# A change to a kernel

A Trainium2 kernel in raw Bass. Each change is traced through the code before it is run; then its result is given, and at the end why.

## The inputs

From the reference program:

~~~python
D_MODEL = 1024
BATCH = 1
SEQ = 128
DEPTH = 1
DEC_BATCH = 1
DEC_SEQ = 512
PAST_LEN = 128
GRID_W = 64
N_HEADS = 8
N_KV_HEADS = 2
GROUP = N_HEADS // N_KV_HEADS
HEAD_DIM = 64
ATTN_WIDTH = N_HEADS * HEAD_DIM
KV_WIDTH = N_KV_HEADS * HEAD_DIM
WINDOW = 128
BLOCK = 128
ROPE_THETA = 10000.0
AXIS_DIM = HEAD_DIM // 2
AXIS_FREQS = AXIS_DIM // 2
CONV_CH = D_MODEL - ATTN_WIDTH
CONV_K = 31
CONV_PAD = CONV_K // 2
IN_WIDTH = ATTN_WIDTH + 2 * KV_WIDTH + 2 * CONV_CH
MIX_WIDTH = ATTN_WIDTH + CONV_CH
N_KEYS = 128
N_EXPERTS = N_KEYS * N_KEYS
PEER_HEADS = 8
PEER_QDIM = 256
PEER_HALF = PEER_QDIM // 2
PEER_TOPK = 16
PEER_TOKEN_BLOCK = 128
EPS = 1e-6
kernel_name = "hybrid_dit_swa_conformer_peer_step"
_drawn_inputs = setup_inputs
def setup_inputs(seed: int = 0) -> dict:
    key = jax.random.key(seed)
    ks = jax.random.split(key, 24)
    f = jnp.float32
    n = lambda k, shape, s: jax.random.normal(k, shape, f) * s
    return {
        "x_prompt": n(ks[0], (BATCH, SEQ, D_MODEL), 1.0),
        "x_sample": n(ks[1], (DEC_BATCH, DEC_SEQ, D_MODEL), 1.0),
        "cache_k": n(ks[2], (DEC_BATCH, DEPTH, PAST_LEN, N_KV_HEADS, HEAD_DIM), 1.0),
        "cache_v": n(ks[3], (DEC_BATCH, DEPTH, PAST_LEN, N_KV_HEADS, HEAD_DIM), 1.0),
        "c": n(ks[4], (DEC_BATCH, D_MODEL), 1.0),
        "c_ctx": n(ks[5], (D_MODEL,), 1.0),
        "norm1": 1.0 + n(ks[6], (DEPTH, D_MODEL), 0.01),
        "norm2": 1.0 + n(ks[7], (DEPTH, D_MODEL), 0.01),
        "w_ada": n(ks[8], (DEPTH, D_MODEL, 6 * D_MODEL), 0.5 * D_MODEL ** -0.5),
        "b_ada": n(ks[9], (DEPTH, 6 * D_MODEL), 0.02),
        "w_in": n(ks[10], (DEPTH, D_MODEL, IN_WIDTH), D_MODEL ** -0.5),
        "w_out": n(ks[11], (DEPTH, MIX_WIDTH, D_MODEL), MIX_WIDTH ** -0.5),
        "q_norm": 1.0 + n(ks[12], (DEPTH, HEAD_DIM), 0.01),
        "k_norm": 1.0 + n(ks[13], (DEPTH, HEAD_DIM), 0.01),
        "attn_sink": n(ks[14], (DEPTH, N_HEADS), 0.5),
        "conv_dw": n(ks[15], (DEPTH, CONV_K, CONV_CH), CONV_K ** -0.5),
        "conv_dw_b": n(ks[16], (DEPTH, CONV_CH), 0.02),
        "conv_ln_g": 1.0 + n(ks[17], (DEPTH, CONV_CH), 0.01),
        "conv_ln_b": n(ks[18], (DEPTH, CONV_CH), 0.02),
        "conv_pw": n(ks[19], (DEPTH, CONV_CH, CONV_CH), CONV_CH ** -0.5),
        "peer_wq": n(ks[20], (DEPTH, D_MODEL, PEER_HEADS * PEER_QDIM), D_MODEL ** -0.5),
        "peer_keys": n(ks[21], (DEPTH, PEER_HEADS, 2, N_KEYS, PEER_HALF), PEER_HALF ** -0.5),
        "peer_u": n(ks[22], (DEPTH, N_EXPERTS, D_MODEL), D_MODEL ** -0.5),
        "peer_v": n(ks[23], (DEPTH, N_EXPERTS, D_MODEL), 1.0),
    }
def setup_inputs(seed=0):
    import zlib
    import numpy as np
    out = dict(_drawn_inputs(seed))
    spreads = {}
    factors = {'cache_k': 3.197,
     'cache_v': 11.356,
     'norm1': 5.718,
     'norm2': 11.131,
     'q_norm': 8.0,
     'k_norm': 5.518,
     'attn_sink': 8.0,
     'conv_dw_b': 4.348,
     'conv_ln_g': 36.58,
     'conv_ln_b': 17.754}
    for name, (base, spread) in spreads.items():
        noise = np.random.default_rng([zlib.crc32(name.encode()), seed]).standard_normal(out[name].shape)
        drawn = base * np.exp(spread * noise) if base else spread * noise
        out[name] = __import__('jax').numpy.asarray(drawn.astype(out[name].dtype))
    for name, factor in factors.items():
        out[name] = (out[name] * factor).astype(out[name].dtype)
    return out
~~~

## The kernel

This version passes the check below. Parts that the changes do not touch are left out, as marked.

~~~python
from contextlib import ExitStack
import concourse.bass as bass
from concourse import mybir
F32 = mybir.dt.float32
F32R = mybir.dt.float32r
BF16 = mybir.dt.bfloat16
U32 = mybir.dt.uint32
ACT = mybir.ActivationFunctionType
ALU = mybir.AluOpType
AX_X = mybir.AxisListType.X
P = 128
D = 1024
DC = D // P
T_L, T_P = 512, 128
N = T_L + T_P
TILES = N // P
TP = TILES - 1
ORDER = (4, 3, 2, 1, 0)
N_GATHER = 2
N_DENSE = TILES - N_GATHER
ND = N_DENSE * P
HEADS, KV, HD = 8, 2, 64
QC = HEADS * HD // P
QK = QC + 1
CC = 4
TAPS, PAD = 31, 15
NY = T_L + PAD + T_P
YP = T_L + PAD
PH = 8
SB = 2 * PH
TOP = 16
SLOTS = PH * TOP
KEYS = 128
EPS = 1e-6
SCALE = HD ** -0.5
MASKED = -1e30
RUNS = [(0, 1, 16), (1, 1, 8), (2, 1, 5), (3, 1, 4), (4, 1, 3), (5, 3, 2), (8, 8, 1)]
CAND = sum(n * w for _, n, w in RUNS)
RING = 4
N_ADA1, N_IN, N_ADA2, N_PW, N_OUT, N_WQ, N_ADA3 = 16, 14, 24, 4, 8, 16, 8
S_ADA1, S_IN, S_PW, S_OUT, S_WQ, S_ADA3, S_END = 0, 16, 54, 58, 66, 82, 90
ADA_G = 4
N_MID = N_ADA2 // ADA_G
ADA_H = ADA_G // 2
N_HALF = N_ADA2 // ADA_H
IN_KINDS = [("a", 0), ("g", 0), ("a", 1), ("g", 1), ("k", 0), ("a", 2), ("g", 2), ("q", 1), ("q", 2), ("a", 3), ("g", 3), ("q", 3), ("q", 4), ("v", 0)]
QK_BLOCK = [b for b, (kind, _) in enumerate(IN_KINDS) if kind in "kq"]
SUM_AFTER = {0: 5, 1: 8, 2: 9}
SPREAD_IN = {6: 0, 9: 1, 10: 2}
TURN_IN = {7: 0, 10: 1, 11: 2}
def in_block(b):
    return S_IN + b + ADA_H * min(b, N_HALF)
def half_block(i):
    return in_block(i) + 1
V_NORM1, V_NORM2, V_BADA, V_COND, V_QG, V_KG, V_CW, V_CB, V_LG, V_LB, V_SINK = 0, 8, 16, 64, 80, 81, 82, 206, 210, 214, 218
V_END = V_SINK + HEADS
C_ID, C_SEL, C_ROT, C_MASK, C_IOTA, C_SUM, C_COS, C_SIN, C_END = 0, 128, 130, 258, 898, 1026, 1028, 1540, 2052
COLS = 32
M_SH1, M_SC1, M_G1, M_SH2, M_SC2, M_G2 = (8 * i for i in range(6))
GSTEPS = SLOTS // 16
NUMBER_STEPS = 2 + len(RUNS)
HEAD_STEPS = 2 * 5 * TILES + len(RUNS) + 5 * TILES + 2
GR = 4
GB = 16
JB = 8
STEPS = KEYS // JB
TG = 32
NG = ND // TG
QUAD = 4
# ... lines 70 to 82 left out
UNITS = attention_units()
N_UNITS = len(UNITS)
SQ_UNIT = 6
TAP_OPS = TAPS + 1
def build(nc, x_in, wblk, vecs, consts, kctx, vctx, keys, table, ublk, vtab, y_out, o_k, o_v):
    ctx = ExitStack()
    with ctx:
        def sb(name, shape, dt=F32):
            return ctx.enter_context(nc.sbuf_tensor(name, shape, dt))
        def sem(name):
            return ctx.enter_context(nc.semaphore(name))
        x = sb("x", [P, DC, N])
        vec = sb("vec", [P, V_END])
        con = sb("con", [P, C_END])
# ... lines 97 to 116 left out
        def view(c0, *shape):
            n = 1
            for k in shape:
                n *= k
            flat = slab[:, c0:c0 + n]
            names = "abcd"[:len(shape)]
            if len(shape) == 1:
                return flat
            return flat.rearrange(f"p ({' '.join(names)}) -> p {' '.join(names)}", **dict(zip(names, shape)))
# ... lines 126 to 130 left out
        GLW = PAD + T_L + PAD + T_P + PAD
# ... lines 132 to 150 left out
        scr = view(25344, 2, TILES, P)
        hit = view(13824, TILES, CAND, TOP)
        place = view(22784, TILES * TOP * CAND // 2).bitcast(BF16).rearrange("p (t n k) -> p t n k", t=TILES, n=CAND)
        cand, cand2, eid = view(17824, TILES, CAND), view(18080, TILES, CAND), view(35456, TILES, CAND)
        hit_last = view(35712, N_GATHER, CAND, TOP)
        half, half_last = view(22784, TILES, TOP, CAND // 2), view(37312, N_GATHER, TOP, CAND // 2)
        ex = view(18608, TILES, PH, TOP)
        count = view(19248, CAND * TOP // 2).bitcast(BF16).rearrange("p (n k) -> p n k", n=CAND)
        accs = (view(9216, 2, D), view(23552, 2, D))
        e1u, e2u = (view(33792 + n, ND).bitcast(U32) for n in (0, ND))
        gnT, away = view(34560, ND), view(34944, 4, KEYS)
        hot_a, hot_b = view(15360, 4, 4, P), view(17408, 4, 4, P)
        gbuf = view(19456, 2, KEYS, TG)
        uraw, vraw = view(5120, 2, 2, DC, P), view(19456, 2, 2, D)
        rows = view(11264, GR, 2 * D)
        gin = view(33792, 2, NG, QUAD * TG)
        wgt = view(36864, 4, ND)
        slab_at = nc.lookup_mloc(slab).addr
        def split(name, c0, shape):
            return nc.alloc_sbuf_tensor_at(name, shape, F32R, offset=slab_at + 4 * c0)
        whi, uhi, vhi = split("whi", 0, [P, 2, ND]), split("uhi", 768, [P, 2, DC, P]), split("vhi", 3072, [P, 2, D])
        ulo, vlo, wlo = split("ulo", 5120, [P, 4, DC, P]), split("vlo", 19456, [P, 4, D]), split("wlo", 36864, [P, 4, ND])
        hhi, hlo = split("hhi", 27648, [P, DC, ND]), split("hlo", 30720, [P, DC, ND])
        g_dram = nc.dram_tensor("g_dram", [KEYS // QUAD, P, NG, QUAD * TG], F32).ap()
        psum = ctx.enter_context(nc.psum_tensor("psum", [P, 8, 512], F32))
        def bank(b, n=1):
            return psum[:, b:b + n, :].rearrange("p a n -> p (a n)")
# ... lines 178 to 181 left out
        znorm = sem("znorm"); rd_set = sem("rd_set"); root_summed = sem("root_summed"); root_inverse = sem("root_inverse"); rooted = sem("rooted"); rot_done = sem("rot_done"); rot_read = sem("rot_read"); qk_ready = sem("qk_ready"); sc_done = sem("sc_done")
        sc_read = sem("sc_read"); mx_ready = sem("mx_ready"); ex_done = sem("ex_done"); p_ready = sem("p_ready"); tp_done = sem("tp_done")
        tp_read = sem("tp_read"); pv_done = sem("pv_done"); attn_ready = sem("attn_ready"); conv_step = sem("conv_step")
        centred = sem("centred"); yscaled = sem("yscaled"); y_ready = sem("y_ready"); sk_done = sem("sk_done"); sk_read = sem("sk_read")
        shifted = sem("shifted"); exped = sem("exped"); picked = sem("picked"); found = sem("found"); looked = sem("looked")
        ranked = sem("ranked"); folded = sem("folded"); number_step = sem("number_step"); valued = sem("valued"); h2_tp = sem("h2_tp")
        h2_tok = sem("h2_tok"); dve_step = sem("dve_step"); topk_step = sem("topk_step"); paced = sem("paced")
        paced_pool = sem("paced_pool"); by_slot = sem("by_slot"); slot_number = sem("slot_number"); slot_set = sem("slot_set"); tried = sem("tried"); dense_looked = sem("dense_looked"); halves_set = sem("halves_set")
        hot_a_set = sem("hot_a_set"); hot_b_set = sem("hot_b_set"); hot_c_set = sem("hot_c_set"); away_set = sem("away_set")
        g_made = sem("g_made"); g_first = sem("g_first"); g_laid = sem("g_laid"); hsplit = sem("hsplit"); uhi_set = sem("uhi_set"); ulo_set = sem("ulo_set")
        vhi_set = sem("vhi_set"); vlo_set = sem("vlo_set"); act_done = sem("act_done"); gel_set = sem("gel_set"); w_set = sem("w_set")
        whi_set = sem("whi_set"); wlo_set = sem("wlo_set"); out_done = sem("out_done"); row_used = sem("row_used")
        ix_copied = sem("ix_copied"); dots = sem("dots"); gelued = sem("gelued"); coef = sem("coef"); acc_set = sem("acc_set")
        summed = sem("summed"); evacuated = sem("evacuated"); fin_tp = sem("fin_tp"); fin_read = sem("fin_read"); stored = sem("stored")
        kv_stored = sem("kv_stored")
        lead_in = [sem(f"lead_in{i}") for i in range(N_ADA1)]
        ring_in = [sem(f"ring_in{i}") for i in range(RING)]
        u_in, v_in, g_in, g_out = ([sem(f"{n}{i}") for i in range(2)] for n in ("u_in", "v_in", "g_in", "g_out"))
        row_in = [sem(f"row_in{i}") for i in range(GR)]
        block = ctx.enter_context(nc.Block())
        def V(col, n=1):
            return vec[:, col:col + n]
        ident = con[:, C_ID:C_ID + P]
        lin, stat = (bank(0, 2), bank(2, 2)), bank(4, 2)
        def g_group(b):
            per = P // TG
            return ORDER[N_GATHER + b // per] * per + b % per
        def token_of(b):
            return g_group(b * 4 // TG) * TG + b * 4 % TG
        def hot_a_split(b):
            return 1 if b % 4 == 3 else 2
        def final_src(k):
            return accs[k][:, 0, :] if k < N_GATHER else rows[:, k - N_GATHER, 0:D]
        @block.sync
        def _(sp):
            def load(blk, n):
                def one(j, i=None):
                    at = blk + j
                    src = wblk[at] if i is None else wblk[bass.ds(i * RING + at, 1)].rearrange("a p c n -> (a p) c n")
                    sp.wait_ge(blk_done, at - RING + 1 if i is None else i * RING + (at - RING + 1))
                    sp.dma_start(ring[:, at % RING], src).then_inc(ring_in[at % RING], 16)
                whole = n // RING
                with sp.Fori(0, whole) as i:
                    for j in range(RING):
                        one(j, i)
                for j in range(whole * RING, n):
                    one(j)
            sp.dma_start(vec[:], vecs).then_inc(ld_vec, 16)
            sp.dma_start(lead[0], wblk[0]).then_inc(lead_in[0], 16)
            sp.dma_start(x[:], x_in).then_inc(ld_x, 16)
            sp.dma_start(con[:, 0:C_ROT], consts[:, 0:C_ROT]).then_inc(ld_sel, 16)
            for j in range(1, N_ADA1):
                sp.dma_start(lead[j], wblk[j]).then_inc(lead_in[j], 16)
# ... lines 235 to 243 left out
            def u_pair(b, r):
                sp.dma_start(uraw[:, b].rearrange("p two c n -> p (two c n)"), ublk[r].rearrange("a p n -> (a p) n")).then_inc(u_in[b], 16)
            def v_pair(b, r):
                sp.dma_start(vraw[:, b].rearrange("p two n -> p (two n)"), vv[r].rearrange("a i n -> (a i) n")).then_inc(v_in[b], 16)
            def weights_quad(b, r):
                sp.dma_start(gin[:, b].rearrange("p g m -> p (g m)"), g_dram[r].rearrange("a i g m -> (a i) (g m)")).then_inc(g_in[b], 16)
            def load_quad(q_, odd, last=False):
                sp.wait_ge(act_done, 4 * q_ - 2)
                u_pair(0, bass.ds(2 * q_, 1))
                sp.wait_ge(out_done, 4 * q_ - 2)
                v_pair(0, bass.ds(2 * q_, 1))
                sp.wait_ge(act_done, 4 * q_)
                u_pair(1, bass.ds(2 * q_ + 1, 1))
                if not last:
                    sp.wait_ge(w_set, 4 * q_)
                    weights_quad(1 - odd, bass.ds(q_ + 1, 1))
                sp.wait_ge(out_done, 4 * q_)
                v_pair(1, bass.ds(2 * q_ + 1, 1))
            def group_out(b, q0, q1, done):
                sp.dma_start(g_dram[q0:q1, :, g_group(b), :].rearrange("q i m -> i q m"),
                             gbuf[:, b % 2].rearrange("p k t -> p (k t)").rearrange("p (q m) -> p q m", m=QUAD * TG)[:, q0:q1, :]).then_inc(done, 16)
            quads = KEYS // QUAD
            sp.wait_ge(blk_done, S_END)
            for b in range(2):
                u_pair(b, slice(b, b + 1))
            for b in range(NG - 1):
                sp.wait_ge(g_laid, 8 * (b + 1))
                group_out(b, 0, quads, g_out[b % 2])
            sp.wait_ge(g_laid, ND // 4)
            group_out(NG - 1, 0, 2, g_first)
            sp.wait_ge(g_out[0], 16 * (NG // 2))
            v_pair(0, slice(0, 1))
            sp.wait_ge(g_out[1], 16 * (NG // 2 - 1))
            sp.wait_ge(g_first, 16)
            for b in range(2):
                weights_quad(b, slice(b, b + 1))
            group_out(NG - 1, 2, quads, g_out[1])
            v_pair(1, slice(1, 2))
            sp.wait_ge(g_out[1], 16 * (NG // 2))
            with sp.Fori(0, (quads - 2) // 2) as i:
                load_quad(2 * i + 1, 1)
                load_quad(2 * i + 2, 0)
            load_quad(quads - 1, 1, True)
            for k in range(TILES):
                t = ORDER[k]
                sp.wait_ge(fin_read, DC * (k + 1))
# ... lines 290 to 292 left out
        def _(pe):
            def weights(seq, i=None):
                if seq < N_ADA1:
                    pe.wait_ge(lead_in[seq], 16)
                    return lead[seq]
                n = 16 * ((seq - N_ADA1) // RING + 1)
                pe.wait_ge(ring_in[seq % RING], n if i is None else i * 16 + n)
                return ring[:, seq % RING]
            def ada(seq, b, j0=0, j1=ADA_G):
                for j in range(j0, j1):
                    w = weights(seq + j - j0)
                    for c in range(DC):
                        at = COLS * (c % 4)
                        last = pe.matmul(psum[at:at + COLS, b, j * P:(j + 1) * P], scond[:, c, :], w[:, c, :], start=(c < 4), stop=(c >= DC - 4))
                    last.then_inc(blk_done, 1)
            def ada_turn(rows_, b, g):
                for j in range(ADA_G):
                    col = 2 * (ADA_G * g + j)
                    last = pe.matmul(psum[:, b, col:col + 2], rows_[:, j * P:(j + 1) * P], con[:, C_SEL:C_SEL + 2], start=True, stop=True)
                return last
            def both(dst, w, src, l0, p0, start, stop):
                pe.matmul(dst[:, 0:512], w, src[:, l0:l0 + T_L], start=start, stop=stop)
                return pe.matmul(dst[:, 512:N], w, src[:, p0:p0 + T_P], start=start, stop=stop)
            def column_sum(src, chunks, k):
                if k:
                    pe.wait_ge(sums_read, k)
                for c in range(chunks):
                    last = both(stat, ones[:], src[:, c, :], 0, T_L, c == 0, c == chunks - 1)
                last.then_inc(sums, 1)
            def linear(dst, w, src, chunks=DC, p0=T_L, fresh=None):
                for c in range(chunks):
                    if fresh is not None:
                        pe.wait_ge(h_ready, fresh + c + 1)
                    last = both(dst, w[:, c, :], src[:, c, :], 0, p0, c == 0, c == chunks - 1)
                last.then_inc(blk_done, 1)
# ... lines 328 to 341 left out
            def root_sums(c):
                pe.wait_ge(lin_act, QK_BLOCK[c] + 1)
                if c:
                    pe.wait_ge(znorm, c)
                else:
                    pe.wait_ge(ld_con, 48)
                    pe.wait_ge(sums_read, 1)
                for t in range(TILES):
                    at = 2 * P + KV * (TILES * c + t)
                    last = pe.matmul(psum[:, 5, at:at + KV], zsq[:, c % 2, t * P:(t + 1) * P], con[:, C_SUM:C_SUM + KV], start=True, stop=True)
                last.then_inc(root_summed, 1)
            def spread_root(c):
                pe.wait_ge(rooted, c + 1)
                if c:
                    pe.wait_ge(znorm, c)
                for t in range(TILES):
                    last = pe.matmul(stat[:, t * P:(t + 1) * P], roots[:, c % 2, t * P:(t + 1) * P], ident, start=True, stop=True)
                last.then_inc(spread, 1)
            def rotate(c, turns):
                pe.wait_ge(znorm, c + 1)
                pe.wait_ge(mod_set, 1 + turns)
                if c:
                    pe.wait_ge(rot_read, c)
                pe.matmul(psum[:, 6, :], con[:, C_ROT:C_ROT + P], z[:, c, 0:T_L], start=True, stop=True).then_inc(rot_done, 1)
            for b, (kind, _) in enumerate(IN_KINDS):
                g = b // 2
# ... lines 368 to 428 left out
            def turned(un):
                nk = UNITS[un][4]
                pe.wait_ge(rd_set, un + 1)
                for j in range(4):
                    k = 4 * un + j
                    if k >= 2:
                        pe.wait_ge(tp_read, k - 1)
                    for b in range(nk):
                        last = pe.matmul(psum[:, 2 * (k % 2), b * P:(b + 1) * P], sm[un % 3][:, j, b * P:(b + 1) * P], diag[:, un % 2, j, :],
                                         start=True, stop=True)
                    last.then_inc(tp_done, 1)
# ... lines 440 to 454 left out
            def conv_sum(src, b, chunks):
                for c in range(chunks):
                    pe.matmul(psum[:, b, :], ones[:], src[:, c, 0:512], start=(c == 0), stop=(c == chunks - 1))
                    last = pe.matmul(psum[:, b + 1, 0:NY - 512], ones[:], src[:, c, 512:NY], start=(c == 0), stop=(c == chunks - 1))
                last.then_inc(sums, 1)
# ... lines 460 to 490 left out
            def out_blocks(i, first):
                for j in range(RING):
                    pe.wait_ge(lin_dve, max(j - 1, 0) + 1 if first else i * RING + j)
                    linear(lin[j % 2], weights(S_OUT + j, None if first else i), mix)
# ... lines 495 to 516 left out
            def query_blocks(i, first):
                for j in range(RING):
                    pe.wait_ge(lin_act, N_IN + N_PW + max(j - 1, 0) if first else i * RING + (N_IN + N_PW + j - 1))
                    linear(lin[j % 2], weights(S_WQ + j, None if first else i), h, fresh=DC if first and j == 0 else None)
                    if first and j < 2:
                        key_scores(j)
                    elif not first or j > 2:
                        key_scores(j - 1, None if first else i)
# ... lines 525 to 569 left out
            def activations(n, jj):
                b = jj % 2
                pe.wait_ge(uhi_set, n + 1)
                pe.wait_ge(ulo_set, n + 1)
                pe.wait_ge(gel_set, n - 1)
                m_ = 0
                for c in range(DC):
                    for w, m in ((uhi[:, b], hhi), (uhi[:, b], hlo), (ulo[:, jj % 4], hhi)):
                        last = pe.matmul(psum[:, b, 0:ND], w[:, c, :], m[:, c, :], start=(m_ == 0), stop=(m_ == 3 * DC - 1))
                        m_ += 1
                last.then_inc(act_done, 1)
            def outputs(n, jj, start, stop):
                b, r = jj % 2, jj % 4
                for s_ in (whi_set, wlo_set, vhi_set, vlo_set):
                    pe.wait_ge(s_, n + 1)
                for t in range(N_DENSE):
                    part = slice(t * P, (t + 1) * P)
                    for half in range(2):
                        cols = slice(512 * half, 512 * (half + 1))
                        for k, (w, m) in enumerate(((whi[:, b], vhi[:, b]), (whi[:, b], vlo[:, r]), (wlo[:, r], vhi[:, b]))):
                            last = pe.matmul(psum[:, 2 + 2 * t + half, :], w[:, part], m[:, cols], start=start and k == 0, stop=stop and k == 2)
                last.then_inc(out_done, 1)
            pe.wait_ge(g_laid, ND // 4)
            for jj in range(JB):
                if jj >= 2:
# ... lines 595 to 614 left out
        def _(act):
            def add_shift(half, col):
                for c in range(DC):
                    act.wait_ge(scaled, DC * half + c + 1)
                    act.activation(h[:, c, 0:T_L], h[:, c, 0:T_L], ACT.Identity, bias=mod[:, col + c, 0:1])
                    act.activation(h[:, c, T_L:N], h[:, c, T_L:N], ACT.Identity, bias=mod[:, col + c, 1:2]).then_inc(h_ready, 1)
# ... lines 621 to 624 left out
            act.activation(h, x[:], ACT.Square).then_inc(squares, 1)
            def copy_rows(done, dst, b):
                act.wait_ge(blk_done, done)
                act.copy(dst, psum[:, b, :]).then_inc(row_copied, 1)
            groups1 = N_ADA1 // ADA_G
            for g in range(groups1):
# ... lines 631 to 635 left out
            for b, (kind, c) in enumerate(IN_KINDS):
                act.wait_ge(blk_done, in_block(b) + 1)
                src = lin[b % 2][:, 0:N]
                if kind == "v":
                    act.copy(vtok.rearrange("p t n -> p (t n)"), src).then_inc(lin_act, 1)
                elif kind in "kq":
                    act.copy(z[:, c, :], src)
# ... lines 643 to 665 left out
            def exps(un):
                b, nk = un % 3, UNITS[un][4]
                act.wait_ge(mx_ready, un + 1)
                for j in range(4):
                    act.activation(sm[b][:, j, 0:nk * P], sm[b][:, j, 0:nk * P], ACT.Exp, bias=nm[:, b, j:j + 1], accum_out=rs[:, b, j:j + 1])
                act.activation(es[:, b, :], sd[:, b, :], ACT.Exp).then_inc(ex_done, 1)
            def lay(un):
                nk = UNITS[un][4]
                if un >= 2:
                    act.wait_ge(pv_done, un - 1)
                for j in range(4):
                    k, at = 4 * un + j, 2 * (j % 2) + j // 2
                    act.wait_ge(tp_done, k + 1)
                    act.copy(pt[:, un % 2, 0:nk, at, :], psum[:, 2 * (k % 2), 0:nk * P].rearrange("p (k n) -> p k n", k=nk)).then_inc(tp_read, 1)
            def mixed(un):
                t, pair, _, _, _ = UNITS[un]
                act.wait_ge(pv_done, un + 1)
                act.copy(mix[:, 2 * pair:2 * pair + 2, t * P:(t + 1) * P],
                         psum[:, 1 + 2 * (un % 2), 0:2 * P].rearrange("p (h n) -> p h n", h=2)).then_inc(attn_ready, 1)
# ... lines 685 to 700 left out
            for b in range(N_PW):
                act.wait_ge(blk_done, S_PW + b + 1)
                act.copy(mix[:, QC + b, :], lin[b % 2][:, 0:N]).then_inc(lin_act, 1)
            with act.Fori(0, N_OUT) as i:
                act.wait_ge(lin_dve, i + 2)
# ... lines 706 to 710 left out
            act.wait_ge(h_ready, 2 * DC)
            act.copy(hhi[:], h[:, :, 0:ND]).then_inc(hsplit, 1)
            def queries(i, first):
                for j in range(RING):
                    act.wait_ge(blk_done, S_WQ + j + 1 if first else i * RING + (S_WQ + j + 1))
                    if not first:
                        act.wait_ge(sk_done, i * RING + (j + 1 - RING))
                    act.copy(q[:, j, :], lin[j % 2][:, 0:N]).then_inc(lin_act, 1)
            queries(0, True)
            with act.Fori(1, N_WQ // RING) as i:
                queries(i, False)
            for k in range(N_GATHER):
                for half in range(2):
                    act.wait_ge(h2_tp, 2 * k + half + 1)
                    act.copy(h2tok[:, k, 512 * half:512 * (half + 1)], psum[:, 2 * k + half, :]).then_inc(h2_tok, 1)
            for g in range(N_ADA3 // ADA_G):
                copy_rows(S_ADA3 + ADA_G * (g + 1), modrow[2][:, g], 4 + g)
            def u_lead(n, jj, first=False):
                act.wait_ge(u_in[jj // 2 % 2], n * 4 - 4 * (jj % 4) + 16)
                if not (first and jj < 2):
                    act.wait_ge(act_done, n - 1)
                act.copy(uhi[:, jj % 2], uraw[:, jj // 2 % 2, jj % 2]).then_inc(uhi_set, 1)
            act.wait_ge(shifted, 1)
            act.activation(ex, ex, ACT.Exp).then_inc(exped, 1)
            act.wait_ge(hsplit, 2)
            for n in range(2):
                u_lead(n, n, True)
            for k in range(N_DENSE):
                t = ORDER[N_GATHER + k]
                act.wait_ge(by_slot, k + 1)
                act.copy(eT[:, t * P:(t + 1) * P], psum[:, k, 0:P]).then_inc(slot_number, 1)
                act.copy(gT[:, t * P:(t + 1) * P], psum[:, k, P:2 * P])
                act.activation(gnT[:, t * P:(t + 1) * P], psum[:, k, P:2 * P], ACT.Copy, scale=-1.0).then_inc(slot_set, 1)
            def distance(b):
                if b % (P // 4) == 0:
                    act.wait_ge(halves_set, b * 4 // P + 1)
                col = token_of(b) + 3
                act.activation(away[:, b % 4, :], con[:, C_IOTA:C_IOTA + KEYS], ACT.Abs, bias=e2T[:, col:col + 1], scale=-1.0).then_inc(away_set, 1)
            def hot_row(b):
                col = token_of(b) + 3
                act.wait_ge(away_set, b + 1)
                if b >= 4:
                    act.wait_ge(g_made, b - 3)
                act.activation(hot_b[:, b % 4, 3, :], away[:, b % 4, :], ACT.Relu, bias=gT[:, col:col + 1], scale=gnT[:, col:col + 1])\
                    .then_inc(hot_c_set, 1)
            act.wait_ge(slot_set, N_DENSE)
            for b in range(3):
                distance(b)
            for b in range(2):
                hot_row(b)
            for b in range(ND // 4):
                if b + 3 < ND // 4:
                    distance(b + 3)
                if b + 2 < ND // 4:
                    hot_row(b + 2)
                group, m = divmod(b, TG // 4)
                act.wait_ge(g_made, b + 1)
                if m == 0 and group >= 2:
                    act.wait_ge(g_out[group % 2], 16 * (group // 2))
                act.copy(gbuf[:, group % 2, :, 4 * m:4 * m + 4],
                         psum[:, 4 + b % 4, :].rearrange("p (t k) -> p k t", t=4)).then_inc(g_laid, 1)
            gwf = gw[:].rearrange("p t s -> p (t s)")
            def v_lead(n, jj, first=False):
                act.wait_ge(v_in[jj // 2 % 2], n * 4 - 4 * (jj % 4) + 16)
                if not (first and jj < 2):
                    act.wait_ge(out_done, n - 1)
                act.copy(vhi[:, jj % 2, :], vraw[:, jj // 2 % 2, jj % 2, :]).then_inc(vhi_set, 1)
            def gelu(n, jj):
                act.wait_ge(act_done, n + 1)
                act.activation(wgt[:, jj % 4, :], psum[:, jj % 2, 0:ND], ACT.Gelu).then_inc(gel_set, 1)
            def w_lead(n, jj):
                act.wait_ge(w_set, n + 1)
                act.copy(whi[:, jj % 2, :], wgt[:, jj % 4, :]).then_inc(whi_set, 1)
            def coefficients(n, jj, static=False):
                for e in range(2):
                    at = 2 * (jj % JB) + e
                    act.wait_ge(dots, 2 * n + (e + 1))
                    act.activation(ge[:, at:at + 1], av[:, at:at + 1], ACT.Gelu).then_inc(gelued, 1)
                    act.wait_ge(gelued, 2 * n + (e + 1))
                    g_col = slice(2 * n + e, 2 * n + e + 1) if static else bass.ds(2 * n + e, 1)
                    act.activation(cf[:, at:at + 1], gwf[:, g_col], ACT.Copy, scale=ge[:, at:at + 1]).then_inc(coef, 1)
# ... lines 792 to 816 left out
            for t in range(N_DENSE):
                k = N_GATHER + t
                act.wait_ge(out_done, KEYS)
                act.wait_ge(summed, N_GATHER)
                act.copy(final_src(k), bank(2 + 2 * ORDER[k], 2)).then_inc(evacuated, 1)
        @block.vector
        def _(v):
            steps = [0]
            def step(ins):
                steps[0] += 1
                return ins.then_inc(dve_step, 1)
            def settle():
                v.wait_ge(dve_step, steps[0])
            def read_mod(k, b, n, col):
                v.wait_ge(ada_tp, k)
                bias = V(V_BADA + col, n).unsqueeze(2).broadcast_to([P, n, 2])
                v.tensor_tensor(mod[:, col:col + n, :], psum[:, b, 0:2 * n].rearrange("p (c k) -> p c k", k=2), bias, ALU.add).then_inc(mod_set, 1)
                v.wait_ge(mod_set, k)
            def norm_gain(half, scale_col, norm_col):
                for k in range(2):
                    step(v.scalar_tensor_tensor(out=gain[:, half, k, :], in0=mod[:, scale_col:scale_col + DC, k], scalar=1.0,
                                                in1=V(norm_col, DC), op0=ALU.add, op1=ALU.mult))
                settle()
            def inverse_mean(k, r, src, width):
                v.wait_ge(sums, k)
                v.tensor_scalar(r, src, 1.0 / width, EPS, ALU.mult, ALU.add).then_inc(sums_read, 1)
                v.wait_ge(sums_read, k)
                v.reciprocal(r, r).then_inc(inverse, 1)
            def rms_scale(half, root_k):
                v.wait_ge(root, root_k)
                for c in range(DC):
                    v.scalar_tensor_tensor(out=h[:, c, 0:T_L], in0=x[:, c, 0:T_L], scalar=gain[:, half, 0, c:c + 1], in1=rb[:, 0:T_L],
                                           op0=ALU.mult, op1=ALU.mult)
                    v.scalar_tensor_tensor(out=h[:, c, T_L:N], in0=x[:, c, T_L:N], scalar=gain[:, half, 1, c:c + 1], in1=rb[:, T_L:N],
                                           op0=ALU.mult, op1=ALU.mult).then_inc(scaled, 1)
# ... lines 852 to 867 left out
            def gate(c, ready):
                v.wait_ge(lin_act, ready)
                step(v.tensor_tensor(gl[:, c, PAD:PAD + T_L], ga[:, c], gg[:, c], ALU.mult))
                step(v.tensor_tensor(gl[:, c, 2 * PAD + T_L:GLW - PAD], gap[:, c], ggp[:, c], ALU.mult))
                settle()
# ... lines 873 to 882 left out
            def inverse_root(c):
                v.wait_ge(root_summed, c + 1)
                at = 2 * P + KV * TILES * c
                step(v.tensor_scalar(rr[:, c, :], psum[:, 5, at:at + KV * TILES], 1.0 / HD, EPS, ALU.mult, ALU.add))
                settle()
                v.reciprocal(rr[:, c, :], rr[:, c, :]).then_inc(root_inverse, 1)
            def unit_root(c):
                v.wait_ge(spread, c + 1)
                v.scalar_tensor_tensor(out=z[:, c, :], in0=z[:, c, :], scalar=V(V_QG if c else V_KG), in1=stat[:, 0:N],
                                       op0=ALU.mult, op1=ALU.mult).then_inc(znorm, 1)
                v.wait_ge(znorm, c + 1)
                if c >= 2:
                    v.wait_ge(qk_ready, c - 1)
                step(v.tensor_tensor(rope[:, c % 2, 0, :], z[:, c, 0:T_L], con[:, C_COS:C_COS + T_L], ALU.mult))
            def place_turn(c):
                v.wait_ge(rot_done, c + 1)
                v.tensor_tensor(rope[:, c % 2, 1, :], psum[:, 6, :], con[:, C_SIN:C_SIN + T_L], ALU.mult).then_inc(rot_read, 1)
                settle()
                v.wait_ge(rot_read, c + 1)
                v.tensor_tensor(z[:, c, 0:T_L], rope[:, c % 2, 0, :], rope[:, c % 2, 1, :], ALU.add).then_inc(qk_ready, 1)
# ... lines 903 to 948 left out
            def reciprocals(un):
                b = un % 3
                v.wait_ge(ex_done, un + 1)
                step(v.tensor_tensor(rd[:, b, :], rs[:, b, :], es[:, b, :], ALU.add))
                settle()
                step(v.reciprocal(rd[:, b, :], rd[:, b, :]))
                settle()
                if un >= 2:
                    v.wait_ge(tp_done, 4 * (un - 1))
                v.tensor_tensor(diag[:, un % 2], ident.unsqueeze(1).broadcast_to([P, 4, P]), rd[:, b, :].unsqueeze(2).broadcast_to([P, 4, P]), ALU.mult)\
                    .then_inc(rd_set, 1)
# ... lines 960 to 964 left out
            for un in range(N_UNITS):
# ... lines 966 to 969 left out
                if un < 2:
                    v.wait_ge(sums_read, 2)
                    v.wait_ge(conv_step, CC * TAP_OPS)
                    for c in range(2 * un, 2 * un + 2):
                        v.tensor_tensor(y[:, c, :], y[:, c, :], rb, ALU.subtract).then_inc(centred, 1)
                if un == SQ_UNIT - 3:
                    v.wait_ge(centred, CC)
# ... lines 977 to 1005 left out
            v.wait_ge(scaled, 2 * DC)
            v.wait_ge(hsplit, 1)
            v.tensor_tensor(hlo[:], h[:, :, 0:ND], hhi[:].bitcast(F32), ALU.subtract).then_inc(hsplit, 1)
            def hold():
                v.sem_inc(paced, 1)
            def numbers(i):
                v.wait_ge(folded, i * TILES)
                v.tensor_reduce(ef[:, :, bass.ds((i - 1) * TOP, TOP)], half, AX_X, ALU.add).then_inc(looked, 1)
            def search(i, first):
                k = [0]
                def tk(ins):
                    k[0] += 1
                    return ins.then_inc(topk_step, 1)
                def own():
                    v.wait_ge(topk_step, i * HEAD_STEPS + (1 + k[0]))
                    hold()
                for s_ in range(2):
                    def sc(t):
                        return psum[:, 4 + 2 * s_ + t // 4, (t % 4) * P:(t % 4 + 1) * P]
# ... lines 1025 to 1074 left out
                assert k[0] == HEAD_STEPS
            v.tensor_copy(count, con[:, C_IOTA:C_IOTA + CAND].unsqueeze(2).broadcast_to([P, CAND, TOP])).then_inc(topk_step, 1)
            search(0, True)
            with v.Fori(1, PH) as i:
# ... lines 1079 to 1081 left out
            def tried_numbers(k):
                t = N_GATHER + k
                v.tensor_tensor(hit[:, t], place[:, t], eid[:, t, :].unsqueeze(2).broadcast_to([P, CAND, TOP]), ALU.mult).then_inc(tried, 1)
            def dense_numbers(k):
                t = N_GATHER + k
                v.wait_ge(tried, k + 1)
                v.tensor_reduce(ef[:, t, (PH - 1) * TOP:PH * TOP], hit[:, t].rearrange("p n k -> p k n"), AX_X, ALU.add).then_inc(dense_looked, 1)
            def u_rest(n, jj):
                v.wait_ge(uhi_set, n + 1)
                v.tensor_tensor(ulo[:, jj % 4], uraw[:, jj // 2 % 2, jj % 2], uhi[:, jj % 2].bitcast(F32), ALU.subtract).then_inc(ulo_set, 1)
            exh = ex.rearrange("p t h k -> p (t h) k")
            v.wait_ge(found, PH)
# ... lines 1094 to 1109 left out
            for k in range(N_DENSE):
# ... lines 1111 to 1121 left out
                for b in range(k * P // 4, (k + 1) * P // 4):
                    if b >= 4:
                        v.wait_ge(g_made, b - 3)
                    for m in range(3):
                        col = token_of(b) + m
# ... lines 1127 to 1132 left out
                if k == 0:
                    v.wait_ge(folded, TILES * (PH - 1) + N_GATHER)
                    v.tensor_reduce(ef[:, 0:N_GATHER, (PH - 1) * TOP:PH * TOP], half_last, AX_X, ALU.add)\
                        .then_inc(looked, 1)
                    v.wait_ge(looked, PH)
                    step(v.tensor_copy(idxu[:, 0:N_GATHER], ef[:, 0:N_GATHER]))
                    settle()
                    for n in range(2):
                        u_rest(n, n)
            v.wait_ge(acc_set, 1)
            v.wait_ge(h2_tok, 2 * N_GATHER)
            def w_rest(n, jj):
                v.wait_ge(whi_set, n + 1)
                v.wait_ge(w_set, n + 1)
                v.tensor_tensor(wlo[:, jj % 4, :], wgt[:, jj % 4, :], whi[:, jj % 2, :].bitcast(F32), ALU.subtract).then_inc(wlo_set, 1)
            def v_rest(n, jj):
                v.wait_ge(vhi_set, n + 1)
                v.tensor_tensor(vlo[:, jj % 4, :], vraw[:, jj // 2 % 2, jj % 2, :], vhi[:, jj % 2, :].bitcast(F32), ALU.subtract).then_inc(vlo_set, 1)
            def weigh(n, jj):
                v.wait_ge(gel_set, n + 1)
                v.wait_ge(g_in[jj // QUAD], 2 * n - 2 * jj + 16)
                m = jj % QUAD
                wb = wgt[:, jj % 4, :].rearrange("p (g t) -> p g t", t=TG)
                v.tensor_tensor(wb, wb, gin[:, jj // QUAD, :, m * TG:(m + 1) * TG], ALU.mult).then_inc(w_set, 1)
            def dot(n, jj, k, e):
                sl = 2 * jj + e
                v.wait_ge(row_in[sl % GR], 8 * n - 8 * (jj % (GR // 2)) + 16)
                v.scalar_tensor_tensor(out=rows[:, sl % GR, 0:D], in0=rows[:, sl % GR, 0:D], scalar=1.0, in1=h2tok[:, k, :],
                                       op0=ALU.mult, op1=ALU.mult, accum_out=av[:, sl:sl + 1]).then_inc(dots, 1)
            def add_row(n, jj, k, e, first=False):
                sl = 2 * jj + e
                v.wait_ge(coef, 2 * n + (e + 1))
                if not first:
                    v.wait_ge(row_used, 2 * n + e)
                v.scalar_tensor_tensor(out=accs[k][:, e, :], in0=rows[:, sl % GR, D:2 * D], scalar=cf[:, sl:sl + 1], in1=accs[k][:, e, :],
                                       op0=ALU.mult, op1=ALU.add).then_inc(row_used, 1)
            def expert_step(i, k, first=False, last=False):
                for jj in range(JB):
                    n = i * JB + jj
                    v_rest(n, jj)
                    if not (last and jj == JB - 1 or first and jj == 0):
                        u_rest(n + 1, (jj + 1) % JB)
                    weigh(n, jj)
                    dot(n, jj, k, 0)
                    w_rest(n, jj)
                    dot(n, jj, k, 1)
                    for e in range(2):
                        add_row(n, jj, k, e, first and jj == 0 and e == 0)
            expert_step(0, 0, True)
            for k in range(N_GATHER):
                if k == 1:
                    v.wait_ge(acc_set, 2)
                    expert_step(GSTEPS, 1)
                with v.Fori(k * GSTEPS + 1, (k + 1) * GSTEPS - k) as i:
# ... lines 1187 to 1189 left out
            for k in range(N_GATHER):
                v.tensor_tensor(accs[k][:, 0, :], accs[k][:, 0, :], accs[k][:, 1, :], ALU.add).then_inc(summed, 1)
            for k in range(TILES):
                t = ORDER[k]
# ... lines 1194 to 1200 left out
        def _(pool):
            pool.memset(scond[:], 0.0).then_inc(cond_zero, 1)
            pool.memset(ones[:], 1.0).then_inc(ones_set, 1)
            def look_up(i, tiles, hit, half):
# ... lines 1205 to 1208 left out
                pool.sem_inc(paced_pool, 1)
                pool.tensor_scalar(bestf[:, :, 0, :], bestf[:, :, 0, :], float(KEYS), None, ALU.mult).then_inc(number_step, 1)
                pool.wait_ge(number_step, i * NUMBER_STEPS + 2)
                at = 0
# ... lines 1213 to 1227 left out
            idxf = idxu[:].rearrange("p t s -> p (t s)")
            def fetch_pair(n, jj, copies, static=False, wait=True):
                q_ = jj % JB
                half = q_ // 4
                if q_ % 4 == 0:
                    pool.tensor_copy(ixr[:, half, :], idxf[:, 2 * n:2 * n + 8] if static else idxf[:, bass.ds(2 * n, 8)]).then_inc(ix_copied, 1)
                    pool.wait_ge(ix_copied, copies)
                for e in range(2):
                    sl = 2 * q_ + e
                    if wait:
                        pool.wait_ge(row_used, 2 * n + (e + 1 - GR))
                    pool.sem_inc(paced_pool, 1)
                    pool.indirect_dma_start(out=rows[:, sl % GR, :], out_offset=None, in_=table,
                                            in_offset=bass.IndirectOffsetOnAxis(ap=ixr[:, half, sl % 8:sl % 8 + 1], axis=0)).then_inc(row_in[sl % GR], 16)
            pool.wait_ge(row_copied, (N_ADA1 + N_ADA2 + N_ADA3) // ADA_G)
            pool.wait_ge(ada_tp, 2 + N_MID)
            pool.wait_ge(hsplit, 2)
            pool.wait_ge(h2_tok, 2 * N_GATHER)
            pool.memset(accs[0], 0.0).then_inc(acc_set, 1)
            for k in range(N_DENSE):
                pool.wait_ge(halves_set, k + 1)
                if k == N_DENSE - 1:
                    fetch_pair(0, 0, 1, True, False)
                for b in range(k * P // 4, (k + 1) * P // 4):
                    if b >= 4:
                        pool.wait_ge(g_made, b - 3)
                    col = token_of(b)
                    for m in range(hot_a_split(b)):
                        last = pool.tensor_scalar(hot_a[:, b % 4, m, :], con[:, C_IOTA:C_IOTA + KEYS], e1T[:, col + m:col + m + 1], None, ALU.is_equal)
                    last.then_inc(hot_a_set, 1)
            pool.wait_ge(g_made, ND // 4)
            fetch_pair(1, 1, 1, True, False)
            pool.wait_ge(g_out[1], 16 * (NG // 2))
            pool.memset(accs[1], 0.0).then_inc(acc_set, 1)
            for n in range(2, JB + 1):
                fetch_pair(n, n, n // 4 + 1, True)
            with pool.Fori(1, STEPS - 1) as i:
                for jj in range(JB):
                    fetch_pair(i * JB + (jj + 1), jj + 1, i * 2 + ((jj + 1) // 4 + 1))
            for jj in range(JB - 1):
                n = KEYS - JB + jj + 1
                fetch_pair(n, jj + 1, n // 4 + 1, True)
    return nc
def constants():
    import numpy as np
    con = np.zeros((P, C_END), np.float32)
    con[:, C_ID:C_ID + P] = np.eye(P)
    for j in range(0, P, COLS):
        con[j, C_SEL] = con[j + 1, C_SEL + 1] = 1.0
# ... lines 1277 to 1298 left out
def kernel(x_prompt, x_sample, cache_k, cache_v, c, c_ctx, norm1, norm2, w_ada, b_ada, w_in, w_out, q_norm, k_norm, attn_sink,
# ... lines 1300 to 1303 left out
    def by_feature(x):
        x = np.asarray(x)
        return np.ascontiguousarray(x.reshape(x.shape[0], -1, P).transpose(2, 1, 0))
    def blocks(w):
        w = np.asarray(w)
        w = w.reshape(w.shape[0] // P, P, w.shape[1] // P, P).transpose(2, 1, 0, 3)
        return np.pad(w, ((0, 0), (0, 0), (0, DC - w.shape[2]), (0, 0)))
# ... lines 1311 to 1327 left out
    def put(col, x):
        x = np.asarray(x)
        vecs[:, col:col + x.shape[1]] = x
# ... lines 1331 to 1334 left out
    put(V_QG, np.tile(np.asarray(q_norm[0]), 2)[:, None])
    put(V_KG, np.tile(np.asarray(k_norm[0]), 2)[:, None])
# ... lines 1337 to 1356 left out
    args = [nc.dram_tensor(n, x.shape, F32, kind="ExternalInput").ap() for n, x in ins.items()]
    args += [nc.dram_tensor(n, x, F32, kind="ExternalOutput").ap() for n, x in outs.items()]
    build(nc, *args)
    got = run_bass_kernel_spmd(nc, [ins], core_ids=[0]).results[0]
    def by_token(y):
        return np.ascontiguousarray(y.transpose(2, 1, 0).reshape(1, y.shape[2], D))
# ... lines 1363 to 1366 left out
~~~

## The check

Each version is built for the chip and then run in the instruction-level simulator with its race detector on. The run must end, and the outputs must be finite and agree with the reference within bounds. A version can fail by a data race, a semaphore race, a deadlock, NaN or inf, wrong values, a read of memory that it has not written, or a refusal by the build. The simulator fills memory that was never written with NaN and refuses most reads of bytes that still belong to an earlier tile.

## Change 1, to the kernel above

~~~diff
--- before.py
+++ after.py
@@ -157,14 +157,16 @@
         ex = view(18608, TILES, PH, TOP)
         count = view(19248, CAND * TOP // 2).bitcast(BF16).rearrange("p (n k) -> p n k", n=CAND)
         accs = (view(9216, 2, D), view(23552, 2, D))
-        e1u, e2u = (view(33792 + n, ND).bitcast(U32) for n in (0, ND))
-        gnT, away = view(34560, ND), view(34944, 4, KEYS)
+        e1u, e2u = (view(3072 + n, ND).bitcast(U32) for n in (0, ND))
+        gnT, away = view(3840, ND), view(4224, 4, KEYS)
         hot_a, hot_b = view(15360, 4, 4, P), view(17408, 4, 4, P)
         gbuf = view(19456, 2, KEYS, TG)
+        v_first = con[:, C_COS:C_COS + D]
         uraw, vraw = view(5120, 2, 2, DC, P), view(19456, 2, 2, D)
         rows = view(11264, GR, 2 * D)
         gin = view(33792, 2, NG, QUAD * TG)
         wgt = view(36864, 4, ND)
+        warm = sb("warm", [P, 1])
         slab_at = nc.lookup_mloc(slab).addr
         def split(name, c0, shape):
             return nc.alloc_sbuf_tensor_at(name, shape, F32R, offset=slab_at + 4 * c0)
@@ -188,7 +190,7 @@
         h2_tok = sem("h2_tok"); dve_step = sem("dve_step"); topk_step = sem("topk_step"); paced = sem("paced")
         paced_pool = sem("paced_pool"); by_slot = sem("by_slot"); slot_number = sem("slot_number"); slot_set = sem("slot_set"); tried = sem("tried"); dense_looked = sem("dense_looked"); halves_set = sem("halves_set")
         hot_a_set = sem("hot_a_set"); hot_b_set = sem("hot_b_set"); hot_c_set = sem("hot_c_set"); away_set = sem("away_set")
-        g_made = sem("g_made"); g_first = sem("g_first"); g_laid = sem("g_laid"); hsplit = sem("hsplit"); uhi_set = sem("uhi_set"); ulo_set = sem("ulo_set")
+        g_made = sem("g_made"); first_in = sem("first_in"); gin_laid = sem("gin_laid"); g_laid = sem("g_laid"); hsplit = sem("hsplit"); uhi_set = sem("uhi_set"); ulo_set = sem("ulo_set")
         vhi_set = sem("vhi_set"); vlo_set = sem("vlo_set"); act_done = sem("act_done"); gel_set = sem("gel_set"); w_set = sem("w_set")
         whi_set = sem("whi_set"); wlo_set = sem("wlo_set"); out_done = sem("out_done"); row_used = sem("row_used")
         ix_copied = sem("ix_copied"); dots = sem("dots"); gelued = sem("gelued"); coef = sem("coef"); acc_set = sem("acc_set")
@@ -266,18 +268,20 @@
             sp.wait_ge(blk_done, S_END)
             for b in range(2):
                 u_pair(b, slice(b, b + 1))
-            for b in range(NG - 1):
+            sp.dma_start(v_first, vtab[0:KEYS * KEYS:KEYS, :]).then_inc(first_in, 16)
+            for b in range(NG - 2):
                 sp.wait_ge(g_laid, 8 * (b + 1))
                 group_out(b, 0, quads, g_out[b % 2])
+            for b in range(2):
+                sp.wait_ge(g_out[b], 16 * (NG // 2 - 1))
+            for b in range(2):
+                sp.dma_start(gin[:, b, 0:NG - 2].rearrange("p g m -> p (g m)"), g_dram[b, :, 0:NG - 2, :].rearrange("i g m -> i (g m)")).then_inc(g_in[b], 16)
+            sp.wait_ge(g_laid, 8 * (NG - 1))
+            group_out(NG - 2, 0, quads, g_out[0])
+            sp.wait_ge(g_out[0], 16 * (NG // 2))
+            sp.dma_start(vraw[:, 0, 1], vtab[1:KEYS * KEYS:KEYS, :]).then_inc(v_in[0], 16)
             sp.wait_ge(g_laid, ND // 4)
-            group_out(NG - 1, 0, 2, g_first)
-            sp.wait_ge(g_out[0], 16 * (NG // 2))
-            v_pair(0, slice(0, 1))
-            sp.wait_ge(g_out[1], 16 * (NG // 2 - 1))
-            sp.wait_ge(g_first, 16)
-            for b in range(2):
-                weights_quad(b, slice(b, b + 1))
-            group_out(NG - 1, 2, quads, g_out[1])
+            group_out(NG - 1, 0, quads, g_out[1])
             v_pair(1, slice(1, 2))
             sp.wait_ge(g_out[1], 16 * (NG // 2))
             with sp.Fori(0, (quads - 2) // 2) as i:
@@ -753,6 +757,7 @@
                     act.wait_ge(g_made, b - 3)
                 act.activation(hot_b[:, b % 4, 3, :], away[:, b % 4, :], ACT.Relu, bias=gT[:, col:col + 1], scale=gnT[:, col:col + 1])\
                     .then_inc(hot_c_set, 1)
+            act.activation(warm[:], con[:, C_IOTA:C_IOTA + 1], ACT.Gelu)
             act.wait_ge(slot_set, N_DENSE)
             for b in range(3):
                 distance(b)
@@ -771,6 +776,10 @@
                          psum[:, 4 + b % 4, :].rearrange("p (t k) -> p k t", t=4)).then_inc(g_laid, 1)
             gwf = gw[:].rearrange("p t s -> p (t s)")
             def v_lead(n, jj, first=False):
+                if first and jj == 0:
+                    act.wait_ge(first_in, 16)
+                    act.copy(vhi[:, 0, :], v_first).then_inc(vhi_set, 1)
+                    return
                 act.wait_ge(v_in[jj // 2 % 2], n * 4 - 4 * (jj % 4) + 16)
                 if not (first and jj < 2):
                     act.wait_ge(out_done, n - 1)
@@ -1139,15 +1148,21 @@
                     settle()
                     for n in range(2):
                         u_rest(n, n)
+            for b in (NG - 2, NG - 1):
+                v.wait_ge(g_laid, 8 * (b + 1))
+                v.tensor_copy(gin[:, :, b, :], gbuf[:, b % 2, 0:2 * QUAD, :].rearrange("p (q k) t -> p q (k t)", q=2)).then_inc(gin_laid, 1)
+            v.wait_ge(gin_laid, 2)
+            v.wait_ge(g_out[0], 16 * (NG // 2))
             v.wait_ge(acc_set, 1)
             v.wait_ge(h2_tok, 2 * N_GATHER)
             def w_rest(n, jj):
                 v.wait_ge(whi_set, n + 1)
                 v.wait_ge(w_set, n + 1)
                 v.tensor_tensor(wlo[:, jj % 4, :], wgt[:, jj % 4, :], whi[:, jj % 2, :].bitcast(F32), ALU.subtract).then_inc(wlo_set, 1)
-            def v_rest(n, jj):
+            def v_rest(n, jj, first=False):
                 v.wait_ge(vhi_set, n + 1)
-                v.tensor_tensor(vlo[:, jj % 4, :], vraw[:, jj // 2 % 2, jj % 2, :], vhi[:, jj % 2, :].bitcast(F32), ALU.subtract).then_inc(vlo_set, 1)
+                whole = v_first if first and jj == 0 else vraw[:, jj // 2 % 2, jj % 2, :]
+                v.tensor_tensor(vlo[:, jj % 4, :], whole, vhi[:, jj % 2, :].bitcast(F32), ALU.subtract).then_inc(vlo_set, 1)
             def weigh(n, jj):
                 v.wait_ge(gel_set, n + 1)
                 v.wait_ge(g_in[jj // QUAD], 2 * n - 2 * jj + 16)
@@ -1169,7 +1184,7 @@
             def expert_step(i, k, first=False, last=False):
                 for jj in range(JB):
                     n = i * JB + jj
-                    v_rest(n, jj)
+                    v_rest(n, jj, first)
                     if not (last and jj == JB - 1 or first and jj == 0):
                         u_rest(n + 1, (jj + 1) % JB)
                     weigh(n, jj)
@@ -1257,10 +1272,11 @@
                     last.then_inc(hot_a_set, 1)
             pool.wait_ge(g_made, ND // 4)
             fetch_pair(1, 1, 1, True, False)
-            pool.wait_ge(g_out[1], 16 * (NG // 2))
-            pool.memset(accs[1], 0.0).then_inc(acc_set, 1)
             for n in range(2, JB + 1):
                 fetch_pair(n, n, n // 4 + 1, True)
+            pool.wait_ge(g_out[1], 16 * (NG // 2))
+            pool.wait_ge(gin_laid, 2)
+            pool.memset(accs[1], 0.0).then_inc(acc_set, 1)
             with pool.Fori(1, STEPS - 1) as i:
                 for jj in range(JB):
                     fetch_pair(i * JB + (jj + 1), jj + 1, i * 2 + ((jj + 1) // 4 + 1))
~~~

### Trace

1. Hunks in order.
 - Views: `e1u`, `e2u`, `gnT`, `away` move from slab columns 33792–35456 to 3072–4736. New `v_first` is `con[:, 1028:2052]`. New 4-byte buffer `warm`.
 - Semaphores: `g_first` goes; `first_in` and `gin_laid` come.
 - SP: a load of `v_first`; groups 0–9 stored in the loop; two partial `gin` loads from `g_dram[b, :, 0:NG - 2, :]`; then group 10's store, a load of `vraw[:, 0, 1]`, group 11's store as one DMA, and `v_pair(1, ...)`.
 - ACT: a Gelu into `warm`; `v_lead(0)` copies from `v_first`.
 - DVE: two copies of `gbuf` into `gin[:, :, b, :]` for b = 10, 11; added waits on `gin_laid` and `g_out[0]`; `v_rest(0)` takes `v_first`.
 - Pool: the `accs[1]` memset moves behind the fetches 2–8 and gains a wait on `gin_laid`.

2. Slab map in fp32 columns: `whi` 0–768, `uhi` 768–2816, `vhi` 3072–5120, `uraw`/`ulo` 5120–9216, `accs[0]` 9216–11264, `rows` 11264–19456, `gbuf[0]` 19456–23552 (also `vraw`/`vlo`), `gbuf[1]` 23552–27648 (`accs[1]` is its first 2048), `hhi`/`hlo` to 33792, `gin` 33792–36864, `wgt` 36864–38400. NG = 384/32 = 12.

3. The moved views lie inside `vhi`: `e1u` 3072–3456, `e2u` 3456–3840, `gnT` 3840–4224, `away` 4224–4736. Does `vhi` overwrite them while live? ACT itself writes `gnT` and `away` and reads them in `hot_row`, before `v_lead`. The printed lay loop runs through `act.wait_ge(g_made, b + 1)` up to 96, which needs every one-hot, and so the halves. The writers of `e1u` and `e2u` are left out. What lay at 3072–5120 before is left out too, but ACT passes `hsplit` 2 and all `h2_tp` waits before its first `slot_number`, and already writes `uhi` just below there. No fault shows.

4. `v_first`: 1028 + 1024 = 2052 = `C_END`, exactly the cos and sin tables. Their printed readers are `unit_root` and `place_turn`, early DVE work behind `qk_ready`. SP issues the load after `blk_done` S_END, far past attention. The later printed readers use `C_IOTA` (898–1026). `vtab[0:KEYS*KEYS:KEYS, :]` gives 128 rows i·128, and start 1 gives rows i·128+1, also 128. With expert number e1·128 + e2 these are the rows of keys 0 and 1. The layout of `vv` is left out.

5. Counts on `v_in[0]`: the key 1 load adds 16; `v_lead(1)` waits 1·4 − 4·1 + 16 = 16; `v_lead(4)` waits 32, met by the next `v_pair(0, ...)`. `v_lead(0)` waits `first_in` 16. `v_rest(0)` writes `vlo[:, 0]` at 19456–20480, inside `gbuf[0]`, whose last store is group 10. DVE waits `g_out[0]` 96 = six stores of 16 first. Closed by that wait.

6. Counts on `g_out`: before the partial loads SP waits 16·5 = 80 on each, which is groups 0–9 complete. `g_out[0]` 96 comes with group 10, `g_out[1]` 96 with group 11. ACT's `g_out[group % 2], 16 * (group // 2)` waits at most 80. `g_in` gets 16 per half, and `weigh` waits 16 for n = 0 to 7, then 32 from n = 8, which `weights_quad` in `load_quad(1)` and `load_quad(2)` supplies. The counts hold.

7. Which groups do the partial loads cover? `group_out` addresses DRAM by `g_group(b)`, not by b:
 `return ORDER[N_GATHER + b // per] * per + b % per`, with per = 4 and ORDER[2:] = (2, 1, 0).
 b = 0..3 gives 8, 9, 10, 11. b = 4..7 gives 4..7. b = 8..11 gives 0, 1, 2, 3.
 So g_group(10) = 2 and g_group(11) = 3.

8. After stores b = 0–9, DRAM groups 8–11, 4–7, 0 and 1 are written. The new load reads `g_dram[b, :, 0:NG - 2, :]`, which is groups 0–9. Groups 2 and 3 are in it and nothing has stored them. Groups 10 and 11, which are stored, are left out.

9. Does something make groups 2 and 3 present before the load, or hold their stores until it ends? The load is issued after `g_out` 80/80. The next SP lines are `sp.wait_ge(g_laid, 8 * (NG - 1))` and `group_out(NG - 2, 0, quads, g_out[0])`, which writes `g_dram[0:32, :, 2, :]`. `g_laid` 88 comes from ACT's copies, and ACT never waits on `g_in`. SP does not wait on `g_in` either. Hence the load's read of `g_dram[0:2, :, 2, :]` and group 10's write of the same bytes have no semaphore between them. Both are DMAs on SP's queue, and the Trainium skill says that two DMAs through the same engine or queue are not ordered; only a wait on the completion semaphore orders them. Group 11's store overlaps the same load in group 3. It waits `g_out[0]` 96 and `g_laid` 96.

10. Is the order between tokens and groups perhaps changed elsewhere, so that index 10 is meant? DVE writes `gin[:, :, b, :]` with b = 10, 11 from `gbuf[:, b % 2, 0:8, :]`, the data of token groups 2 and 3. `weigh` multiplies `wgt`, viewed as (g t) over tokens 0–383 of `hhi`, by `gin` in the same g order. Later quads come through `weights_quad` in DRAM (token) order. So for keys 0–7, token groups 10 and 11 would get the gates of groups 2 and 3, and groups 2 and 3 would get whatever DRAM held. The index is wrong on both sides.

11. The DVE copy otherwise: source [P, 2, 128] from (q k) t with k = 4, destination `gin[:, :, b, :]` [P, 2, 128]; the shapes match. It writes columns of `gin` disjoint from the partial loads. `gbuf[1]`'s first keys are read before the `accs[1]` memset through `gin_laid` 2.

12. `gin` also covers `eid` (35456–35706) and part of `hit_last` (35712–37312). The partial load follows laying of b = 79, which follows the start of DVE's third k. DVE waited `folded` and `looked` PH at the end of k = 0. No new hazard shows there.

13. The Pool move: `fetch_pair(2)` waits `row_used` 1, from DVE's first `add_row`, which needs `acc_set` 1, `gin_laid` and `g_out[0]`, none of them from the moved memset. `acc_set` 2 is waited only at k = 1. No cycle is found.

14. Ranking. The fault is in steps 7–10. The load and group 10's store touch the same DRAM bytes with nothing to order them, on every schedule. The read also takes bytes never written, which the simulator fills with NaN; those would enter `weigh` and the dense sum, and with finite filling the values would still be wrong. The NaN surfaces at a compute instruction later, while the unordered DRAM pair is met as group 10's store follows the load. The forecast is a data race on `g_dram`, with an unwritten or NaN read as the near alternative.

Verdict before the run: it fails with a data race (chance of passing: 3 in 100).

### Result

The version produced NaN or inf.

~~~text
NonfiniteError: g_dram has 32768 nan elements, 20%
~~~

## Trying a fix

Steps 7 to 10 found this. Each partial load reads 128 · 10 · 128 = 163840 elements of `g_dram`; groups 2 and 3 hold 128 · 2 · 128 = 32768, the message's 20%. Both the load's slice and the index of the copies into `gin` need `g_group` order.

~~~diff
--- before.py
+++ after.py
@@ -276,5 +276,6 @@
                 sp.wait_ge(g_out[b], 16 * (NG // 2 - 1))
             for b in range(2):
-                sp.dma_start(gin[:, b, 0:NG - 2].rearrange("p g m -> p (g m)"), g_dram[b, :, 0:NG - 2, :].rearrange("i g m -> i (g m)")).then_inc(g_in[b], 16)
+                for lo, hi in ((0, g_group(NG - 2)), (g_group(NG - 1) + 1, NG)):
+                    sp.dma_start(gin[:, b, lo:hi].rearrange("p g m -> p (g m)"), g_dram[b, :, lo:hi, :].rearrange("i g m -> i (g m)")).then_inc(g_in[b], 16)
             sp.wait_ge(g_laid, 8 * (NG - 1))
             group_out(NG - 2, 0, quads, g_out[0])
@@ -1151,5 +1152,5 @@
             for b in (NG - 2, NG - 1):
                 v.wait_ge(g_laid, 8 * (b + 1))
-                v.tensor_copy(gin[:, :, b, :], gbuf[:, b % 2, 0:2 * QUAD, :].rearrange("p (q k) t -> p q (k t)", q=2)).then_inc(gin_laid, 1)
+                v.tensor_copy(gin[:, :, g_group(b), :], gbuf[:, b % 2, 0:2 * QUAD, :].rearrange("p (q k) t -> p q (k t)", q=2)).then_inc(gin_laid, 1)
             v.wait_ge(gin_laid, 2)
             v.wait_ge(g_out[0], 16 * (NG // 2))
@@ -1166,5 +1167,5 @@
             def weigh(n, jj):
                 v.wait_ge(gel_set, n + 1)
-                v.wait_ge(g_in[jj // QUAD], 2 * n - 2 * jj + 16)
+                v.wait_ge(g_in[jj // QUAD], 2 * n - 2 * jj + 32)
                 m = jj % QUAD
                 wb = wgt[:, jj % 4, :].rearrange("p (g t) -> p g t", t=TG)
~~~

The loads now take groups 0, 1 and 4 to 11, all stored once `g_out` is 80 and 80, and touch no bytes of the last two stores. DVE fills groups 2 and 3. Two loads per half raise `g_in` to 32, so `weigh` waits 32, then 48 after `weights_quad`; that refill is ordered behind the first wait by `w_set`. The remaining risk is a left-out reader of a moved view, or the layout of `vv`, hidden until now. Chance of passing: 85 in 100.

The patched version passed the check.

The run confirms the index repair and the doubled count together; no hunk was tested alone, and the patched version was not run on a chip. The patch cures the fault: every group read has been stored, and `weigh` waits for both loads of its half. The early loads and on-chip copies stay; each half costs one DMA more. The other slip, in the copies' index, is mended too. The risk that the forecast names rests on left-out lines.

## Why change 1 failed

The deciding rule is the check's: memory never written holds NaN, so a slice may be read only after every storage group in it has been stored. Storage order is `g_group(b)`, not b.

Before the change the first two quads were safe: SP waited `g_out[0]` 96, `g_out[1]` 80 and `g_first` 16 before `weights_quad`, which covers all twelve groups of those quads.

A chip would be harmed (not run): by the code, groups 2 and 3 would take whatever DRAM held, and token groups 10 and 11 the gates of 2 and 3.

The trace in hindsight. Steps 7, 8 and 10 found the cause and both halves of the wrong index. Step 14 went wrong in ranking: "The NaN surfaces at a compute instruction later, while the unordered DRAM pair is met as group 10's store follows the load." It assumed, unchecked, that a DMA may carry NaN without complaint. The message names `g_dram`, the source of the load.

The printed order also pointed there. SP issues the loads right after `g_out` reaches 80 on both; only then comes `sp.wait_ge(g_laid, 8 * (NG - 1))` and the store. The unwritten read is thus the earlier event, and the pair of step 9 needs the later store as well.

Steps 9 and 14 put that pair too broadly. Within one ring, which is one queue of one DMA engine, a later packet's write does come after an earlier packet's read, and here the load that reads is issued first. Nothing is ordered across engines, over which the packets of both DMAs may be spread. The pair is therefore a hazard wherever the same bytes fall to different engines, not "on every schedule", and the run stopped without reporting it. The patched version does not have the pair, since its loads skip groups 2 and 3.

To carry over. When a load is moved ahead of the last stores of a permuted loop, list the storage indices already written and compare them with the slice read. If a missing index also makes a later race, rank the read of unwritten bytes first, as it comes earlier.
